# A change to a kernel

A Trainium2 kernel in raw Bass. Each change is traced through the code before it is run; then its result is given, and at the end why.

## The inputs

From the reference program:

~~~python
D_MODEL = 2048
BATCH = 1
SEQ = 256
DEPTH = 1
PLE_DIM = 256
MIX_WIDTH = D_MODEL
HG_KEY = 128
HG_VAL = 128
HG_WIDTH = MIX_WIDTH // 2
HG_HEADS = HG_WIDTH // HG_KEY
ATT_HEAD_DIM = 128
ATT_WIDTH = MIX_WIDTH - HG_WIDTH
ATT_HEADS = ATT_WIDTH // ATT_HEAD_DIM
DILATED_BRANCHES = ((128, 1), (512, 4), (2048, 16))
ATT_BLOCK = 128
CHUNK = 64
D_FF = 5632
CONV_WIDTH = 3
EPS = 1e-6
IN_SIZES = (HG_WIDTH, HG_WIDTH, HG_WIDTH, HG_WIDTH, ATT_WIDTH, ATT_WIDTH, ATT_WIDTH)
IN_COLS = sum(IN_SIZES)
Q_BLOCK = 128
MIX_WIDTH_2 = D_MODEL
DIFF_HEADS = 4
DIFF_QK_DIM = 128
DIFF_V_DIM = 2 * DIFF_QK_DIM
DIFF_WIDTH = DIFF_HEADS * DIFF_V_DIM
GMLP_CHUNK = 128
GMLP_GROUPS = 8
GMLP_GROUP_DIM = 128
GMLP_WIDTH = GMLP_GROUPS * GMLP_GROUP_DIM
IN_DIM = 3 * DIFF_HEADS * 2 * DIFF_QK_DIM // 2 * 2 // 2 * 1 + 0
IN_DIM = 2 * (DIFF_HEADS * 2 * DIFF_QK_DIM) + DIFF_WIDTH + 2 * GMLP_WIDTH
NUM_BUCKETS = 32
MAX_DISTANCE = 128
FFN_HIDDEN = ((8 * D_MODEL // 3 + 255) // 256) * 256
def setup_inputs(seed=0):
    out = dict(first_inputs(seed))
    for name, value in second_inputs(seed + 1).items():
        if name != "x":
            out[name + "_2"] = value
    return out
def setup_inputs(seed=0):
    import zlib
    import numpy as np
    out = dict(_drawn_inputs(seed))
    spreads = {}
    factors = {'conv_b': 2.922,
     'ffn_norm_g_2': 2.906,
     'lambda_q1_2': 5.532,
     'lambda_k2_2': 64.0,
     'subln_g_2': 3.622,
     'gmlp_ln_g_2': 5.632,
     'gmlp_ln_b_2': 23.254,
     'gmlp_b_2': 4.703}
    for name, (base, spread) in spreads.items():
        noise = np.random.default_rng([zlib.crc32(name.encode()), seed]).standard_normal(out[name].shape)
        drawn = base * np.exp(spread * noise) if base else spread * noise
        out[name] = __import__('jax').numpy.asarray(drawn.astype(out[name].dtype))
    for name, factor in factors.items():
        out[name] = (out[name] * factor).astype(out[name].dtype)
    return out
~~~

## The kernel

This version passes the check below. Parts that the changes do not touch are left out, as marked.

~~~python
import itertools
from contextlib import ExitStack
import concourse.bass as bass
import numpy as np
from concourse import mybir
ALU = mybir.AluOpType
ACT = mybir.ActivationFunctionType
AX = mybir.AxisListType
F32 = mybir.dt.float32
F32R = mybir.dt.float32r
U32 = mybir.dt.uint32
P = 128
# ... lines 13 to 17 left out
CH = 2048
# ... lines 19 to 31 left out
HALVES = {"out1": 10, "down1": 36, "down1b": 38, "pg1": 40, "out2": 54, "down2": 80, "down2b": 82, "pg2": 84}
# ... lines 33 to 35 left out
H_AFTER = {"out1": "up", "down1": "pg1", "pg1": "in2", "out2": "glu", "down2": "pg2", "pg2": "out"}
# ... lines 37 to 41 left out
SEVEN = {"down2": (3, 5, 7, 9, 11, 13, 15, 17), "down2b": (3, 5, 7, 9, 11, 13, 15, 17)}
SEVEN_BEFORE = {"down2": 0, "down2b": 8}
# ... lines 44 to 48 left out
PHASES = [("in1", 7, 8, 4), ("out1", 2, 8, 4), ("pe1", 1, 2, 1), ("up", 11, 8, 4), ("down1", 1, 22, 11),
          ("down1b", 1, 22, 11), ("pe2", 1, 2, 1), ("pg1", 2, 8, 4), ("in2", 5, 8, 4), ("out2", 2, 8, 4),
          ("glu", 11, 8, 4), ("down2", 1, 22, 11), ("down2b", 1, 22, 11), ("pg2", 2, 8, 4)]
OUT_PIECES = [(0, 0, 1024), (0, 1024, 1024), (1, 0, 512), (1, 512, 512), (1, 1024, 512)]
FIRST_HALVES = 5
RAW = 4
# ... lines 55 to 69 left out
def in_turn(ph, i):
    return ph == "out2" or ph in ("pg1", "in2", "glu", "pg2") and isinstance(i, int) and i == 0
def stream_plan():
    plan, chunk, group, used = {}, 0, 0, [0] * RAW
    last = [None] * RAW
    for name, iters, body, per in PHASES:
        uses = [len(range(s, body, RAW)) for s in range(RAW)]
        back = [[RAW] * body for _ in range(2)]
        for i in range(iters):
            for j in range(body):
                c = chunk + i * body + j
                if last[j % RAW] is not None:
                    back[min(i, 1)][j] = min(back[min(i, 1)][j], c - last[j % RAW])
                last[j % RAW] = c
        plan[name] = dict(iters=iters, body=body, per=per, chunk=chunk, group=group,
                          used=list(used), uses=uses, back=back)
        chunk += iters * body
        group += 2 * IN1_ROWS if name == "in1" else 0
        used = [u + iters * n for u, n in zip(used, uses)]
    return plan
def two_blocks_program(nc: bass.Bass, t: dict, out: bass.AP):
    plan = stream_plan()
    ctx = ExitStack()
    with ctx:
# ... lines 94 to 96 left out
        def sem(name):
            if name not in sems:
                sems[name] = ctx.enter_context(nc.semaphore(name))
            return sems[name]
        raw = [sb(f"raw{i}", [P, CH]) for i in range(RAW)]
# ... lines 102 to 205 left out
        sums = [xw(4096 + 1536 * n, 1536) for n in range(2)]
        sums_low = [xa_r[:, 4096 + 1536 * n:4096 + 1536 * (n + 1)] for n in range(2)]
        sums_high = {"down2": xa_r[:, 0:1536], "down2b": ff_r[:, 0:1536]}
        form_slots = {"down2": [xw(1536 + 1024 * n, 1024) for n in range(2)], "down2b": [ffw(1536 + 1024 * n, 1024) for n in range(2)]}
        form_factors = {"down2": [xa_r[:, 1536 + 1024 * n:1536 + 1024 * (n + 1)] for n in range(2)],
                        "down2b": [ff_r[:, 1536 + 1024 * n:1536 + 1024 * (n + 1)] for n in range(2)]}
        first_product = {"down2": xw(3584, 512), "down2b": ffw(3584, 512)}
        product_sums = {ph: [form_slots[ph][0][:, 0:512], form_slots[ph][0][:, 512:1024]] for ph in SEVEN}
# ... lines 214 to 221 left out
        def staged_half(blocks, a):
            return blocks.rearrange("p (i a k r) -> p a k i r", i=4, a=2, r=32)[:, a]
        def staged_tile(blocks, k):
            return blocks.rearrange("p (i a k r) -> p k a i r", i=4, a=2, r=32)[:, k]
# ... lines 226 to 264 left out
        def chunk_no(ph, i, j):
            return plan[ph]["chunk"] + i * plan[ph]["body"] + j
        def seven_no(ph, c):
            return SEVEN_BEFORE[ph] + SEVEN[ph].index(c)
        def landed_count(ph, j):
            return (plan[ph]["used"][j % RAW] + j // RAW + 1) * 16
        def iterations(eng, ph, body, peel=0, unroll=False, tail=0):
            n = plan[ph]["iters"]
# ... lines 273 to 282 left out
        def steps(by_iteration):
            return lambda i: by_iteration[i]() if isinstance(i, int) and i in by_iteration else None
# ... lines 285 to 289 left out
        def _(sp):
            def weight(w, k0, nk, c0, n):
                return w.rearrange("(k p) n -> p k n", p=P)[:, k0:k0 + nk, bass.ds(c0, n)]
            def load(ph, i, j, src, peeled=True):
                pl = plan[ph]
                s = j % RAW
                c = chunk_no(ph, i, j)
                if not (ph == "in1" and isinstance(i, int) and i == 0 and j < RAW):
                    back = pl["back"][i > 0][j] if isinstance(i, int) else \
# ... lines 299 to 301 left out
                sp.dma_start(raw[s][:, :].rearrange("p (k n) -> p k n", k=k), src).then_inc(sem(f"raw_landed{s}"), 16)
            def columns(ph, mats, width, kts=KT, at=None, order=None, peel=0, column=None, after=None):
                def body(i):
                    for j in range(plan[ph]["body"]):
                        if at and j in at:
                            at[j](i)
                        if ph == "in1" and isinstance(i, int) and i == 0 and j < RAW:
# ... lines 309 to 323 left out
            def first_weights(j, half, landed):
                sp.dma_start(raw[j][:, 1024 * half:1024 * (half + 1)].rearrange("p (k n) -> p k n", k=2),
# ... lines 326 to 378 left out
            def load_down_row(i):
                sp.wait_ge(sem("up_low"), plan["up"]["iters"])
                load_row("down1", t["ln_ffn_post"])
            def load_final_row(i):
                if i == 0:
                    sp.wait_ge(sem("chunks_multiplied"), plan["pg2"]["chunk"])
# ... lines 385 to 395 left out
            def load_second_p(i):
                sp.wait_ge(sem("up_product"), plan["up"]["iters"])
                sp.wait_ge(sem("p_landed"), 96)
                load_p(2, t["p_2"][0, 0].rearrange("(a p) d -> p a d", p=P))
            def put_away(ph):
                no = int(ph[-1])
                sp.wait_ge(sem("pe_read"), 4 * no)
                sp.dma_start(embeds_dram[no - 1], pe_out[ph]).then_inc(sem("pe_stored"), 16)
# ... lines 404 to 407 left out
            def take_back(ph):
                no = int(ph[-1])
                sp.wait_ge(sem("pe_stored"), 16 * no)
                sp.dma_start(pe_back[ph], embeds_dram[no - 1]).then_inc(sem("pe_loaded"), 16)
            def take_first(i):
                sp.wait_ge(sem("chunks_multiplied"), plan["down1"]["chunk"])
                take_back("pe1")
            def take_second():
                sp.wait_ge(sem("h_ready"), H_READY["pg2"] + 4)
                sp.wait_ge(sem("chunks_multiplied"), plan["pg2"]["chunk"])
# ... lines 418 to 432 left out
            def paired(ph, w, c0, at):
                for j in range(plan[ph]["body"]):
# ... lines 435 to 437 left out
                    if j - 2 in SEVEN[ph]:
                        take_forms(ph, j - 2)
            def put_forms(e):
                first = (e - 1) * 1024
                sp.wait_ge(sem("forms_low"), e)
                sp.dma_start(forms_dram[:, first:first + 1024] if isinstance(e, int) else forms_dram[:, bass.ds(first, 1024)],
                             forms[:, :].bitcast(F32)).then_inc(sem("forms_stored"), 16)
            def take_forms(ph, c):
                n, first = SEVEN[ph].index(c), (c // 2 - 1) * 1024
                sp.wait_ge(sem("forms_stored"), 16 * (c // 2))
                sp.wait_ge(sem("chunks_multiplied"), chunk_no(ph, 0, c - 4) + 1 if n >= 2 else plan[ph]["chunk"])
                sp.dma_start(form_factors[ph][n % 2].bitcast(F32), forms_dram[:, first:first + 1024]).then_inc(sem(f"forms_landed{n % 2}"), 16)
            def put_h(i):
                if isinstance(i, int) and i == 0:
# ... lines 452 to 457 left out
            def take_h(i):
                sp.wait_ge(sem("up_summed1"), plan["up"]["iters"])
                for n in range(3):
                    sp.dma_start(h_parts[n], h_dram[n]).then_inc(sem("h_back"), 16)
            def earlier(f):
                return lambda i: None if isinstance(i, int) and i == 0 else f(i)
# ... lines 464 to 480 left out
            def at_step(n, f):
                return lambda i: f() if isinstance(i, int) and i == n else None
# ... lines 483 to 488 left out
            columns("up", [(t["w_up"][0], 0), (t["w_up"][0], FF)], 512, peel=2,
                    at={1: earlier(lambda i: put_up_blocks(i - 1, 0)), 2: earlier(lambda i: take_up_blocks(i - 1, 0)),
                        5: earlier(lambda i: put_up_blocks(i - 1, 1)), 6: put_h},
                    after=lambda i: put_away("pe1") if isinstance(i, int) and i == 0 else None)
            w = t["w_down"][0]
            columns("down1", [(w, 0), (w, 512)], 1024, kts=FT,
                    at={1: lambda i: put_up_blocks(plan["up"]["iters"] - 1, 0), 2: lambda i: take_up_blocks(plan["up"]["iters"] - 1, 0),
                        5: lambda i: put_up_blocks(plan["up"]["iters"] - 1, 1), 6: lambda i: take_up_blocks(plan["up"]["iters"] - 1, 1),
# ... lines 497 to 564 left out
            def glu_fifth(i):
                if isinstance(i, int) and i == 0:
                    take_h_blocks("glu", 2)
                elif not isinstance(i, int) or i >= 3:
                    put_forms(i - 2)
            columns("glu", [(t["ffn_w1_2"][0], 0), (t["ffn_w3_2"][0], 0)], 512, peel=3,
                    at={4: at_step(0, lambda: put_h_blocks("glu", 2)), 5: glu_fifth,
                        6: lambda i: put_h_blocks("glu", 3) if isinstance(i, int) and i == 0 else put_blocks(i),
                        7: lambda i: take_h_blocks("glu", 3) if isinstance(i, int) and i == 0 else take_blocks(i)})
            w = t["ffn_w2_2"][0]
            paired("down2", w, 0,
                   at={6: lambda: put_blocks(plan["glu"]["iters"]), 7: lambda: take_blocks(plan["glu"]["iters"])})
# ... lines 577 to 583 left out
            for no, (a, c0, n) in enumerate(OUT_PIECES):
                sp.wait_ge(sem("out_rows_too"), no + 1)
# ... lines 586 to 607 left out
        def _(pool):
# ... lines 609 to 636 left out
            pool.wait_ge(sem("modulo_ready"), 2)
            then(pool.memset(count, 1.0))
            then(pool.affine_select(out=count[:, 0:P], in_=count[:, 0:P], compare_op=ALU.is_ge, fill=0.0,
                                    base=1 - P, pattern=[[1, P]], channel_multiplier=1))
            for b in range(3):
                then(pool.tensor_tensor(count[:, b * P:(b + 1) * P], count[:, b * P:(b + 1) * P],
                                        modulo if b else mirrored_modulo, ALU.add))
            then(pool.affine_select(out=count[:, P:S], in_=count[:, P:S], compare_op=ALU.is_ge, fill=0.0,
                                    base=0, pattern=[[1, P]], channel_multiplier=-1))
            pool.affine_select(out=count[:, S:S + P], in_=count[:, S:S + P], compare_op=ALU.is_ge, fill=0.0,
                               base=0, pattern=[[-1, P]], channel_multiplier=1).then_inc(sem("masks_ready"), 1)
            def up_products(i):
                pool.wait_ge(sem("up_gate_ready"), i + 1)
                pool.wait_ge(sem("up_conv1"), i * 8 + 8)
                pool.tensor_tensor(ff_sum[1][:, :, :], ff_out[0][:, :, :], ff_out[1][:, :, :], ALU.mult)\
                    .then_inc(sem("up_product"), 1)
                pool.wait_ge(sem("up_high"), i + 1)
                pool.tensor_tensor(g[:, bass.ds(i * 4, 4), S:2 * S], ff_sum[1][:, :, :],
                                   g[:, bass.ds(i * 4, 4), 0:S].bitcast(F32), ALU.subtract).then_inc(sem("up_low"), 1)
            def form_sums(e):
                if not (isinstance(e, int) and e == FORM_TILES[0]):
                    pool.wait_ge(sem("forms_stored"), (e - 1) * 16)
                of = lambda k, a: staged_tile(staged, k)[:, a]
                s1, s2, s3, s4 = [forms_work[:, 512 + P * n:512 + P * (n + 1)].rearrange("p (i r) -> p i r", r=32) for n in range(4)]
                pool.tensor_tensor(s3, of(2, 0), of(2, 1), ALU.subtract)
                pool.tensor_tensor(s1, of(2, 1), of(3, 1), ALU.add).then_inc(sem("forms_summed"), 1)
                pool.wait_ge(sem("forms_summed"), e * 3 - 2)
                pool.tensor_tensor(s2, s1, of(2, 0), ALU.subtract).then_inc(sem("forms_summed"), 1)
                pool.wait_ge(sem("forms_summed"), e * 3 - 1)
                pool.tensor_tensor(s4, of(3, 0), s2, ALU.subtract).then_inc(sem("forms_summed"), 1)
            def form_lows(e):
                pool.wait_ge(sem("forms_high"), e)
                pool.tensor_tensor(forms[:, 512:1024], forms_work[:, 512:1024], forms[:, 0:512].bitcast(F32), ALU.subtract)\
# ... lines 670 to 675 stand in the diff
                for a in range(2):
                    last = pool.tensor_tensor(in_blocks(g[:, bass.ds(i * 4, 4), S + a * P:S + (a + 1) * P]), staged_half(staged, a),
                                              in_blocks(g[:, bass.ds(i * 4, 4), a * P:(a + 1) * P].bitcast(F32)), ALU.subtract)
# ... lines 679 to 690 stand in the diff
            def high(ph, i, j):
                pl = plan[ph]
                s = j % RAW
                if j >= pl["body"]:
                    s, i, j = j - pl["body"], i + 1, j - pl["body"]
                c = chunk_no(ph, i, j)
                act.wait_ge(sem(f"raw_landed{s}"), (i * pl["uses"][s] + (pl["used"][s] + j // RAW + 1)) * 16)
                if c >= SPLIT if isinstance(c, int) else True:
# ... lines 699 to 708 stand in the diff
                c = chunk_no(ph, i, j)
                act.wait_ge(sem(f"raw_landed{j % RAW}"), (i * pl["uses"][j % RAW] + (pl["used"][j % RAW] + j // RAW + 1)) * 16)
                if c >= SPLIT:
                    act.wait_ge(sem("chunks_multiplied"), c - SPLIT + 1)
                A(w_hi[j % SPLIT][:, 0:1024], raw[j % RAW][:, 0:1024], ACT.Copy).then_inc(sem("first_half_high"), 1)
                A(w_hi[j % SPLIT][:, 1024:2048], raw[j % RAW][:, 1024:2048], ACT.Copy).then_inc(sem("w_hi_ready"), 1)
            def root_table(cell=63):
                A(stat[:, cell:cell + 1], eps[:, 0:1], ACT.Sqrt).then_inc(sem("table_loaded"), 1)
            def token_roots(name):
                at = NORMS[name]
                act.wait_ge(sem("tokens_summed"), NORM_NO[name])
                A(tok[:, at + 10:at + 12], tok[:, at + 8:at + 10], ACT.Sqrt, bias=eps[:, 0:1], scale=1.0 / D)\
                    .then_inc(sem("tokens_rooted"), 1)
            def mixed_square(name, n, gr, chunks, half):
                m = 4 * (name == "down1") + n
                o = square_out[name]
                if n:
                    act.wait_ge(sem("mixed_squared"), 2 * m)
                act.wait_ge(sem("half_multiplied"), half)
                A(o[:, 0:512], bank(2 * gr), ACT.Square, accum_out=sum_at(name, 0, n)).then_inc(sem("mixed_squared"), 1)
                act.wait_ge(sem("chunks_multiplied"), chunks)
                A(o[:, 512:1024], bank(2 * gr + 1), ACT.Square, accum_out=sum_at(name, 1, n)).then_inc(sem("mixed_squared"), 1)
            def row_squares(name, q):
                if q:
                    act.wait_ge(sem("rows_squared"), ROWS_SQUARED[name] + q)
                act.wait_ge(sem("h_ready"), H_READY[name] + q + 1)
                for a in range(2):
                    last = A(square_out[name][:, 512 * a:512 * (a + 1)], row_quad(h_rows, q)[:, a, :], ACT.Square, accum_out=sum_at(name, a, q))
                last.then_inc(sem("rows_squared"), 1)
            def turned_high(ph, q):
                gain, x = FACTORS[ph]
                act.wait_ge(sem("turned"), TURNED[ph] + q + 1)
                src = bank(turn_bank(q), 2)
# ... lines 742 to 758 left out
            def first(f):
                return lambda i: f() if isinstance(i, int) and i == 0 else None
            def stream(ph, at=None, peel=0, unroll=False, tail=0, started=False, late=False):
                at = at or {}
                last = ph == NPH[-1]
                final = (plan[ph]["iters"] - 1, plan[ph]["body"] - 1)
                def body(i):
                    for j in range(plan[ph]["body"]):
                        if not (last and i == plan[ph]["iters"] - 1 and j + SPLIT >= plan[ph]["body"]) \
                                and not (late and (i, j) == final) and not (started and isinstance(i, int) and i == 0 and j == 0):
# ... lines 769 to 773 left out
            act.dma_start(raw[0][:, 0:1024].rearrange("p (k n) -> p k n", k=2),
# ... lines 775 to 784 left out
            def first_high(k, done_):
                c = slice(512 * k, 512 * (k + 1))
                A(w_hi[0][:, c], raw[0][:, c], ACT.Copy).then_inc(sem(done_), 1)
# ... lines 788 to 808 left out
            A(w_hi[1][:, 0:1024], raw[1][:, 0:1024], ACT.Copy).then_inc(sem("first_half_high"), 1)
            x_high_part(6, "factor_high")
            act.wait_ge(sem("raw_landed1"), 16)
            A(w_hi[1][:, 1024:2048], raw[1][:, 1024:2048], ACT.Copy).then_inc(sem("w_hi_ready"), 1)
# ... lines 813 to 837 left out
            def rows(no, dst, gr, f):
                act.wait_ge(sem("chunks_multiplied"), 8 * IN1_ROWS + 4 * no + 4)
# ... lines 840 to 850 left out
            def query_evacuation(no):
                act.wait_ge(sem("chunks_multiplied"), 8 * IN1_ROWS + 4 * no + 4)
                if no:
                    act.wait_ge(sem("blocks_turned"), no)
                for a in range(2):
                    last = A(query_rows[:, a, :], bank(2 * (no % 2) + a), ACT.Copy, scale=tok[:, 4 + a:5 + a])
# ... lines 857 to 921 left out
            def done(ph, i, j):
                return chunk_no(ph, i, j) + 1
# ... lines 924 to 928 left out
            def embed_group(ph, n):
                no = int(ph[-1])
                if n % 2 == 0:
                    act.wait_ge(sem("embed_half"), 2 * (no - 1) + n // 2 + 1)
                else:
                    act.wait_ge(sem("chunks_multiplied"), chunk_no(ph, 0, n // 2) + 1)
# ... lines 935 to 960 left out
            def up_evacuation(i, gr):
                act.wait_ge(sem("chunks_multiplied"), done("up", i, 4 * gr + 3))
                act.wait_ge(sem("up_scale_ready"), 1)
                if isinstance(i, int) and (i, gr) == (0, 0):
# ... lines 965 to 970 left out
            def up_columns(i, gr):
                act.wait_ge(sem("blocks_loaded"), i * 128 + (64 * gr + 64 + 64 * IN1_TURNS))
                if not (isinstance(i, int) and i == 0):
# ... lines 974 to 977 left out
            def affine(ph, gr):
                def f(i):
                    act.wait_ge(sem(f"{ph}_summed{gr}"), i + 1)
                    if not (isinstance(i, int) and i == 0):
# ... lines 982 to 991 left out
            def silu_gate(i):
                act.wait_ge(sem("chunks_multiplied"), done("glu", i, 6 if in_turn("glu", i) else 3))
                act.wait_ge(sem("glu_scale_ready"), 1)
                if not (isinstance(i, int) and i == 0):
# ... lines 996 to 1007 left out
            def earlier_glu(i):
                if not (isinstance(i, int) and i == 0):
# ... lines 1010 to 1013 left out
            def glu_sixth(i):
                if isinstance(i, int) and i == 0:
                    silu_gate(0)
                elif not isinstance(i, int) or i - 1 in FORM_TILES:
                    form_high(i - 1)
            def earlier(f, n=1):
                return lambda i: None if isinstance(i, int) and i < n else f(i - n)
# ... lines 1021 to 1031 left out
            ups = plan["up"]["iters"]
# ... lines 1033 to 1055 left out
            def sigmoid(ph, n):
                act.wait_ge(sem("chunks_multiplied"), done(ph, n // 2, 6 + n if in_turn(ph, n // 2) else 4 * (n % 2) + 3))
# ... lines 1058 to 1071 left out
            def map_evacuation(n):
                act.wait_ge(sem("chunks_multiplied"), done("in2", n // 2, 6 + n if n < 2 else 4 * (n % 2) + 3))
# ... lines 1074 to 1079 left out
            def unit_gelu(gr):
                act.wait_ge(sem("chunks_multiplied"), done("in2", 4, 4 * gr + 3))
# ... lines 1082 to 1092 left out
            def gate_gelu(gr):
                act.wait_ge(sem("chunks_multiplied"), done("in2", 2, 4 * gr + 3))
# ... lines 1095 to 1099 left out
            def diff_values(gr):
                act.wait_ge(sem("chunks_multiplied"), done("in2", 3, 4 * gr + 3))
# ... lines 1102 to 1160 left out
                0: steps({0: lambda: factor_high(0), 1: lambda: row_squares("glu", 1)}),
                2: steps({1: lambda: staged_high("glu", 0)}),
                3: steps({0: lambda: factor_high(1)}),
                4: steps({1: lambda: staged_high("glu", 1)}),
                7: steps({0: lambda: row_squares("glu", 0), 1: lambda: row_squares("glu", 2)})})
            stream("glu", {0: first(lambda: row_squares("glu", 3)),
                           1: first(lambda: (token_roots("glu"), staged_high("glu", 2))), 2: earlier_glu,
                           3: lambda i: staged_high("glu", 3) if isinstance(i, int) and i == 0 else silu_gate(i),
                           6: glu_sixth}, peel=2, tail=1)
            glus = plan["glu"]["iters"]
            def copy_first_product(ph):
                act.wait_ge(sem("chunks_multiplied"), chunk_no(ph, 0, SEVEN[ph][-1]) + 1)
                A(first_product[ph], bank(4), ACT.Copy).then_inc(sem("first_product"), 1)
            stream("down2", unroll=True, at={
                2: lambda i: glu_high(glus - 1),
                SEVEN["down2"][-1]: lambda i: copy_first_product("down2")})
            stream("down2b", unroll=True, at={
                6: lambda i: staged_high("pg2", 0),
                10: lambda i: staged_high("pg2", 1),
                SEVEN["down2b"][-1]: lambda i: copy_first_product("down2b")})
# ... lines 1181 to 1207 left out
            act.wait_ge(sem("chunks_multiplied"), done("pg2", 1, 7))
# ... lines 1209 to 1216 left out
        def _(pe):
# ... lines 1218 to 1254 left out
            def group_free(ph, i, gr):
# ... lines 1256 to 1268 left out
                elif ph == "up" and isinstance(i, int) and i == 0:
# ... lines 1270 to 1272 left out
                elif ph == "down1":
                    pe.wait_ge(sem("up_rows"), plan["up"]["iters"] * 2 + (gr - 1))
                elif ph == "glu" and isinstance(i, int) and i == 0:
                    pe.wait_ge(sem("h_ready"), H_READY["glu"] + 3 + gr)
                elif ph in ("glu", "down2"):
                    n = plan["glu"]["iters"] if ph == "down2" else i
# ... lines 1279 to 1297 left out
            def last_chunks(x, gr, i, j0):
# ... lines 1299 to 1307 left out
                pe.wait_ge(sem("w_lo_ready"), chunk_no(NPH[-1], i, j0 + 1) + 1)
                part_of(j0 + 1, 0, 2, 2).then_inc(sem("half_multiplied"), 1)
                part_of(j0, 1, 0, 4).then_inc(sem("chunks_multiplied"), 1)
                part_of(j0 + 1, 1, 0, 4).then_inc(sem("chunks_multiplied"), 1)
            def stream(ph, x, ready=None, order=None, at=None, middle=None, tail=0, peel=0, unroll=False, inside=None):
                pl = plan[ph]
                per = pl["per"]
                name, base = ready
                def body(i):
                    for j in range(pl["body"]):
# ... lines 1318 to 1329 left out
                        else:
                            pe.wait_ge(sem("w_lo_ready"), chunk_no(ph, i, j) + 1)
# ... lines 1332 to 1334 left out
                        begun = isinstance(i, int) and i == 0
                        rows = ph != "in1" or i >= IN1_ROWS
                        if opening:
# ... lines 1338 to 1348 left out
                            last.then_inc(sem("chunks_multiplied"), 1)
                            continue
                        if ph == NPH[-1] and i == pl["iters"] - 1 and j >= pl["body"] - 2:
# ... lines 1352 to 1374 left out
                        last.then_inc(sem("chunks_multiplied"), 1)
# ... lines 1376 to 1380 left out
            def eight_products(ph, j, hi, lo):
                for gr in range(2):
                    if j == 0:
                        group_free(ph, 0, gr)
                    for a in range(2):
                        for k in range(2):
                            x = g[:, 2 * j + k, :]
                            c = slice((2 * k + gr) * 512, (2 * k + gr + 1) * 512)
                            last = three(2 * gr + a, x[:, a * P:(a + 1) * P], x[:, S + a * P:S + (a + 1) * P], hi[:, c], lo[:, c],
                                         j == 0 and k == 0, j == plan[ph]["body"] - 1 and k == 1)
                        if j == plan[ph]["body"] - 1 and gr != a:
                            last.then_inc(sem("half_multiplied"), 1)
                return last
            def seven_products(ph, j, hi, lo):
                no, n = seven_no(ph, j), SEVEN[ph].index(j)
                begin, end = n == 0, j == SEVEN[ph][-1]
# ... lines 1397 to 1400 left out
                if begin and no:
# ... lines 1402 to 1407 left out
                pe.wait_ge(sem("sums_low"), no + 1)
                hi, lo = sums_high[ph], sums_low[no % 2]
# ... lines 1410 to 1412 left out
            def landed_forms(ph, n):
                before = len(range(n % 2, len(SEVEN["down2"]), 2)) if ph == "down2b" else 0
                return 16 * (before + n // 2 + 1)
            def paired(ph, name):
                for j in range(plan[ph]["body"]):
                    pe.wait_ge(sem(name), j // 2 + 1)
                    pe.wait_ge(sem("w_lo_ready"), chunk_no(ph, 0, j) + 1)
                    products = seven_products if j in SEVEN[ph] else eight_products
                    products(ph, j, w_hi[j % SPLIT][:, :], w_lo[j % SPLIT][:, :]).then_inc(sem("chunks_multiplied"), 1)
            def embedding(ph, after, turned):
                no = int(ph[-1])
                pe.wait_ge(sem("p_ready"), no)
                for j in range(2):
                    pe.wait_ge(sem("w_lo_ready"), chunk_no(ph, 0, j) + 1)
                    hi = w_hi[j][:, :].rearrange("p (k n) -> p k n", k=2)
                    lo = w_lo[j][:, :].rearrange("p (k n) -> p k n", k=2)
                    for c in range(2):
                        if j:
                            pe.wait_ge(sem("pe_read"), 4 * (no - 1) + c + 1)
# ... lines 1432 to 1441 left out
                    last.then_inc(sem("chunks_multiplied"), 1)
# ... lines 1443 to 1497 left out
            def in_runs(z, hd, a):
                blocks = gw(z + 1024 * (hd // 4), 1024).rearrange("p (i a k r) -> p k a i r", i=4, a=2, r=32)[:, hd % 4]
                return blocks[:, a] if a < 2 else blocks
# ... lines 1501 to 1638 left out
            paired("down2", "glu_low")
# ... lines 1640 to 1642 left out
        def _(dve):
# ... lines 1644 to 1649 left out
            def low(ph, i, j):
                pl = plan[ph]
                if j >= pl["body"]:
                    i, j = i + 1, j - pl["body"]
                dve.wait_ge(sem("w_hi_ready"), chunk_no(ph, i, j) + 1)
                V.tensor_tensor(w_lo[j % SPLIT][:, :], raw[j % RAW][:, :], w_hi[j % SPLIT][:, :].bitcast(F32),
                                ALU.subtract).then_inc(sem("w_lo_ready"), 1)
            def low_halves(ph, i, j, no):
                s = j % RAW
                dve.wait_ge(sem("first_half_high"), no)
                V.tensor_tensor(w_lo[j % SPLIT][:, 0:1024], raw[s][:, 0:1024], w_hi[j % SPLIT][:, 0:1024].bitcast(F32),
                                ALU.subtract).then_inc(sem("first_half_low"), 1)
                dve.wait_ge(sem("w_hi_ready"), chunk_no(ph, i, j) + 1)
                V.tensor_tensor(w_lo[j % SPLIT][:, 1024:2048], raw[s][:, 1024:2048], w_hi[j % SPLIT][:, 1024:2048].bitcast(F32),
                                ALU.subtract).then_inc(sem("w_lo_ready"), 1)
# ... lines 1665 to 1722 left out
            def staged_low(ph, q):
# ... lines 1724 to 1726 left out
                if gain is None:
                    for a in range(2):
                        last = V.tensor_tensor(in_blocks(x[:, 4 * q:4 * q + 4, S + a * P:S + (a + 1) * P]), staged_half(h_staged[ph][q], a),
                                               in_blocks(x[:, 4 * q:4 * q + 4, a * P:(a + 1) * P].bitcast(F32)), ALU.subtract)
                else:
                    for k, a in itertools.product(range(4), range(2)):
                        xk = x[:, 4 * q + k, :].rearrange("p (b a i r) -> p b a i r", b=2, a=2, r=32)
                        last = V.scalar_tensor_tensor(xk[:, 1, a], staged_tile(h_staged[ph][q], k)[:, a], c_of(gain, 4 * q + k, 1),
                                                      xk[:, 0, a].bitcast(F32), ALU.mult, ALU.subtract)
                last.then_inc(sem("factor_ready"), 1)
            def gained_low(x, q, src, gain):
                highs[0] += 1
                dve.wait_ge(sem("factor_high"), highs[0])
                for k in range(4):
                    last = V.scalar_tensor_tensor(x[:, 4 * q + k, S:2 * S], src[:, k, :], c_of(gain, 4 * q + k, 1),
                                                  x[:, 4 * q + k, 0:S].bitcast(F32), ALU.mult, ALU.subtract)
                last.then_inc(sem("factor_ready"), 1)
            def low_part(x, q, src):
                highs[0] += 1
                dve.wait_ge(sem("factor_high"), highs[0])
                V.tensor_tensor(x[:, 4 * q:4 * q + 4, S:2 * S], src, x[:, 4 * q:4 * q + 4, 0:S].bitcast(F32),
                                ALU.subtract).then_inc(sem("factor_ready"), 1)
            def first(f):
                return lambda i: f() if isinstance(i, int) and i == 0 else None
            def stream(ph, evac=None, peel=0, at=None, unroll=False, tail=0, started=False, before=None, early=False):
                pl = plan[ph]
# ... lines 1753 to 1755 left out
                def skipped(i, j):
                    late = {"out1": 1, "down1b": 1}.get(ph, 0)
                    return isinstance(i, int) and (i == pl["iters"] - 1 and j >= pl["body"] - late
                                                   or started and i == 0 and j == 0)
                def begun(i, j):
                    return ph == "in1" and isinstance(i, int) and i == 0 and j < 2
                def body(i):
                    for j in range(pl["body"]):
# ... lines 1764 to 1766 left out
                        if early and q == per - 1:
                            dve.wait_ge(sem("chunks_multiplied"), chunk_no(ph, i, j) + 1)
                            evac(i, gr)
                        if not (last and i == pl["iters"] - 1 and j + SPLIT >= pl["body"]):
                            if last and (i, j + SPLIT) == (pl["iters"] - 1, pl["body"] - 1):
# ... lines 1772 to 1776 left out
                        if evac and not early and q == per - 1 and not (last and (i, j) == (pl["iters"] - 1, pl["body"] - 1)):
                            dve.wait_ge(sem("chunks_multiplied"), chunk_no(ph, i, j) + 1)
# ... lines 1779 to 1782 left out
            def slab(ap, i, gr):
                if isinstance(i, int):
# ... lines 1785 to 1799 left out
            def x_low_part(k0, done_):
                for k in (k0, k0 + 1):
                    last = V.scalar_tensor_tensor(xa[:, k, S:2 * S], bank(4, 4)[:, k * S:(k + 1) * S], c_of("ln_mix_pre", k, 1),
                                                  xa[:, k, 0:S].bitcast(F32), ALU.mult, ALU.subtract)
                last.then_inc(sem(done_), 1)
            def first_difference(k, no, ready, done_):
                c = slice(512 * k, 512 * (k + 1))
                dve.wait_ge(sem(ready), no)
                V.tensor_tensor(w_lo[0][:, c], raw[0][:, c], w_hi[0][:, c].bitcast(F32), ALU.subtract).then_inc(sem(done_), 1)
# ... lines 1809 to 1819 left out
            V.tensor_tensor(w_lo[1][:, 0:1024], raw[1][:, 0:1024], w_hi[1][:, 0:1024].bitcast(F32), ALU.subtract)\
# ... lines 1821 to 1824 left out
            V.tensor_tensor(w_lo[1][:, 1024:2048], raw[1][:, 1024:2048], w_hi[1][:, 1024:2048].bitcast(F32), ALU.subtract)\
# ... lines 1826 to 1835 left out
            def x_scale():
# ... lines 1837 to 1841 left out
                V.tensor_tensor(lb[:, 0:8], c_of("lb_logits", 0, 8), c_of("lb_logits", 0, 8), ALU.subtract).then_inc(sem("lb_centered"), 1)
# ... lines 1843 to 1850 left out
            def lower_bounds():
# ... lines 1852 to 1854 left out
                then(V.tensor_tensor(lb[:, 0:8], lb[:, 8:16], lb[:, 8:16], ALU.subtract))
# ... lines 1856 to 1867 left out
            def turn_queries(no):
                dve.wait_ge(sem("rows_read"), no + 1)
                if no:
                    dve.wait_ge(sem("blocks_stored"), 16 * no)
# ... lines 1872 to 1884 left out
            def late_queries():
                dve.wait_ge(sem("chunks_multiplied"), 16)
# ... lines 1887 to 1915 left out
            def relative(l):
# ... lines 1917 to 1921 left out
                if l == 0:
                    d, bc = by_chunk(level_half(0, 0)), by_chunk(b)
                    end = lambda c: bc[:, :, c, CHUNK - 1:CHUNK].broadcast_to([P, HH, CHUNK])
                    sums = suffix.rearrange("p (n c) t -> p n c t", c=2)
                    total = lambda c: sums[:, :, c, CHUNK:CHUNK + 1].broadcast_to([P, HH, CHUNK])
                    dm = by_chunk(level_half(0, 1))
                    V.tensor_tensor(d[:, :, 0, :], end(0), bc[:, :, 0, :], ALU.subtract)
                    V.tensor_tensor(dm[:, :, 0, :], total(0), sums[:, :, 0, 0:CHUNK], ALU.subtract)
                    V.tensor_tensor(dm[:, :, 1, :], total(1), sums[:, :, 1, 0:CHUNK], ALU.subtract)
                    then(V.tensor_tensor(d[:, :, 1, :], end(1), bc[:, :, 1, :], ALU.subtract))
# ... lines 1932 to 1938 left out
                V.tensor_tensor(early, ref, b1, ALU.subtract)
                if m == CHUNK:
                    V.tensor_copy(late, b2)
                    mirrored = by_chunk(level_half(l, 1))
                    sums = suffix.rearrange("p (n c) t -> p n c t", c=2)
                    V.tensor_copy(mirrored[:, :, 1, :], sums[:, :, 1, 0:CHUNK])
                    V.tensor_tensor(mirrored[:, :, 0, :], sums[:, :, 0, CHUNK:CHUNK + 1].broadcast_to([P, HH, CHUNK]),
                                    sums[:, :, 0, 0:CHUNK], ALU.subtract).then_inc(sem("level_rel"), 1)
                    return
                V.tensor_tensor(late, b2, ref, ALU.subtract)
# ... lines 1949 to 1951 left out
                V.tensor_tensor(block_half(chunks, m, 1), s_early, ref, ALU.subtract)
                V.tensor_tensor(block_half(chunks, m, 0), ref, s_late, ALU.subtract).then_inc(sem("level_rel"), 1)
# ... lines 1954 to 2067 left out
            def embed_parts(n):
                dve.wait_ge(sem("p_high"), n)
                for a in range(2):
                    last = V.tensor_tensor(in_blocks(p_x[:, :, S + a * P:S + (a + 1) * P]), staged_half(p_in[n - 1], a),
                                           in_blocks(p_x[:, :, a * P:(a + 1) * P].bitcast(F32)), ALU.subtract)
# ... lines 2073 to 2101 left out
            def turn_up(i, gr):
                dve.wait_ge(sem("up_rows"), i * 2 + (gr + 1))
                if isinstance(i, int) and (i, gr) == (0, 0):
# ... lines 2105 to 2119 left out
            def earlier_tap(gr, tap):
                return lambda i: None if isinstance(i, int) and i == 0 else convolve(i - 1, gr, tap)
# ... lines 2122 to 2124 left out
            ups = plan["up"]["iters"]
# ... lines 2126 to 2155 left out
            then(V.tensor_tensor(lam[:, 4:5], lam[:, 3:4], lam[:, 2:3], ALU.subtract))
# ... lines 2157 to 2224 left out
            def diff_low(q):
# ... lines 2226 to 2228 left out
                for k in range(4):
                    last = V.scalar_tensor_tensor(g[:, 4 * q + k, S:2 * S], bank(4 + 2 * q, 2)[:, k * S:(k + 1) * S],
                                                  c_of("subln_g_2", k % 2, 1), g[:, 4 * q + k, 0:S].bitcast(F32), ALU.mult, ALU.subtract)
# ... lines 2232 to 2252 left out
                23: lambda: map_sums(1, d1, 24),
                24: lambda: (map_sums(2, d0, 16), map_inverses(), normalized(d1, 40, S)),
                25: lambda: (gate_mean(), normalized(d0, 32, P), difference(d0), difference(d1).then_inc(sem("diff_probs"), 1)),
                26: standardize,
                27: gate_gain,
                28: gate_shift,
                30: add_bias,
                34: normed_diff,
                37: lambda: diff_low(0),
                38: lambda: (diff_low(1), factor_product(0))}))
            def add_rows(ph, n, gr):
                hq = row_quad(h_rows, n)
                V.tensor_tensor(hq, hq, halves_of(bank(2 * gr, 2)), ALU.add).then_inc(sem("h_ready"), 1)
            stream("out2", lambda i, gr: add_rows("out2", 2 * i + gr, gr), unroll=True, early=True,
                   at={0: steps({0: lambda: factor_low(0)}), 2: steps({0: lambda: factor_product(1), 1: lambda: staged_low("glu", 0)}),
                       3: steps({0: lambda: factor_low(1)}), 4: steps({1: lambda: staged_low("glu", 1)}),
                       6: lambda i: turn_h("glu", 2 * i), 7: lambda i: turn_h("glu", 2 * i + 1)})
            def glu_product(i, gr):
                if gr == 0:
                    return
                dve.wait_ge(sem("glu_gate_ready"), i + 1)
                dve.wait_ge(sem("blocks_turned"), i + BEFORE_GLU)
                for a in range(2):
                    last = V.scalar_tensor_tensor(glu_rows[:, a, :], bank(2 + a), tok[:, NORMS["glu"] + 12 + a:NORMS["glu"] + 13 + a],
                                                  glu_gate[:, a, :], ALU.mult, ALU.mult)
                last.then_inc(sem("glu_product"), 1)
                dve.wait_ge(sem("glu_product"), i + 1)
                if not (isinstance(i, int) and i == 0):
                    dve.wait_ge(sem("glu_low"), i)
                dve.wait_ge(sem("blocks_stored"), i * 16 + 16 * BEFORE_GLU)
                for a in range(2):
                    last = V.transpose(block_columns(block_turned, a), glu_rows[:, a, :].rearrange("p (k j c) -> p k j c", k=4, c=32))
                last.then_inc(sem("blocks_turned"), 1)
# ... lines 2286 to 2304 stand in the diff
                dve.wait_ge(sem("sums_high"), no + 1)
                V.tensor_tensor(sums_low[no % 2], sums[no % 2], sums_high[ph].bitcast(F32), ALU.subtract).then_inc(sem("sums_low"), 1)
            def block_of(n, a):
                return h_rows[:, a, 512 * n:512 * (n + 1)]
            def merge_products(ph, n):
                dve.wait_ge(sem("first_product"), 1 + n // 2)
                u, u3 = product_sums[ph]
                V.tensor_tensor(block_of(n, 0), block_of(n, 0), first_product[ph], ALU.add)
                then(V.tensor_tensor(u, first_product[ph], bank(6), ALU.add))
                V.tensor_tensor(u3, u, bank(7), ALU.add)
                then(V.tensor_tensor(u, u, bank(5), ALU.add))
            def add_products(ph, n):
                u, u3 = product_sums[ph]
                V.tensor_tensor(block_of(n + 1, 0), block_of(n + 1, 0), u, ALU.add)
                V.tensor_tensor(block_of(n, 1), block_of(n, 1), u3, ALU.add)
                then(V.tensor_tensor(block_of(n + 1, 1), block_of(n + 1, 1), u3, ALU.add))
                V.tensor_tensor(block_of(n + 1, 1), block_of(n + 1, 1), bank(5), ALU.add).then_inc(sem("products_read"), 1)
                dve.wait_ge(sem("products_read"), 1 + n // 2)
            def add_pair(ph, n):
                dve.wait_ge(sem("half_multiplied"), HALVES[ph] + 1)
                for gr in range(2):
                    if gr:
                        dve.wait_ge(sem("chunks_multiplied"), chunk_no(ph, 0, plan[ph]["body"]))
                    hq = row_quad(h_rows, n + gr)
                    V.tensor_tensor(hq, hq, halves_of(bank(2 * gr, 2)), ALU.add).then_inc(sem("h_ready"), 1)
            def paired(ph, n, at):
                done_at = SEVEN[ph][-1]
                for j in range(plan[ph]["body"]):
                    if j == plan[ph]["body"] - 1:
                        add_pair(ph, n)
# ... lines 2335 to 2346 stand in the diff
                        add_products(ph, n)
                    if j in at:
                        at[j]()
            paired("down2", 0, {})
            paired("down2b", 2, {3: lambda: turn_h("pg2", 0), 6: lambda: staged_low("pg2", 0), 7: lambda: turn_h("pg2", 1),
                                 10: lambda: staged_low("pg2", 1), 21: lambda: (turn_h("pg2", 2), turn_h("pg2", 3))})
            def final_gain(n):
                dve.wait_ge(sem("h_ready"), H_READY["out"] + n + 1)
                if n == 0:
                    dve.wait_ge(sem("gain_row_landed"), 16 * GAIN_ROW_NO["out"])
                gain = gain_row["out"][:, 512 * n:512 * (n + 1)].rearrange("p (o c) -> p o c", o=1).broadcast_to([P, 2, 512])
                return V.tensor_tensor(row_quad(final_rows, n), row_quad(h_rows, n), gain, ALU.mult)
            stream("pg2", lambda i, gr: gate("pg2", 2 * i + gr) if (i, gr) != (1, 1) else None,
                   at={0: steps({1: lambda: final_gain(0)}), 2: steps({1: lambda: final_gain(1)}),
                       1: steps({0: lambda: staged_low("pg2", 2)}), 3: steps({0: lambda: staged_low("pg2", 3)}), 6: steps({1: lambda: final_gain(2)})}, unroll=True)
            at = NORMS["out"]
            for a in range(2):
                dve.wait_ge(sem("last_sigmoid"), a + 1)
                g3 = sigmoids["pg2"][1][:, 512 * a:512 * (a + 1)]
                then(V.tensor_tensor(g3, g3, pe_rows["pe2"][3][:, 512 * a:512 * (a + 1)], ALU.mult))
                hq = row_quad(h_rows, 3)[:, a, :]
                V.tensor_tensor(hq, hq, g3, ALU.add).then_inc(sem("last_added"), 1)
                dve.wait_ge(sem("last_added"), a + 1)
                V.tensor_tensor(row_quad(final_rows, 3)[:, a, :], hq, gain_row["out"][:, 1536:2048], ALU.mult)\
                    .then_inc(sem("final_gained"), 1)
                dve.wait_ge(sem("rows_squared"), ROWS_SQUARED["out"] + 3)
                dve.wait_ge(sem("last_squared"), a + 1)
                V.tensor_reduce(tok[:, at + 8 + a:at + 9 + a], tok[:, at + 4 * a:at + 4 * a + 4], AX.X, ALU.add)\
                    .then_inc(sem("tokens_summed"), 1)
                dve.wait_ge(sem("tokens_rooted"), NORM_NO["out"] + a)
                dve.wait_ge(sem("final_gained"), a + 1)
                V.reciprocal(tok[:, at + 12 + a:at + 13 + a], tok[:, at + 10 + a:at + 11 + a]).then_inc(sem("out_scale_ready"), 1)
                dve.wait_ge(sem("out_scale_ready"), a + 1)
# ... lines 2380 to 2403 left out
~~~

## The check

Each version is built for the chip and then run in the instruction-level simulator with its race detector on. The run must end, and the outputs must be finite and agree with the reference within bounds. A version can fail by a data race, a semaphore race, a deadlock, NaN or inf, wrong values, a read of memory that it has not written, or a refusal by the build. The simulator fills memory that was never written with NaN and refuses most reads of bytes that still belong to an earlier tile.

## Change 1, to the kernel above

~~~diff
--- before.py
+++ after.py
@@ -670,6 +670,8 @@
                     .then_inc(sem("forms_low"), 1)
             def glu_lows(i):
                 formed = not isinstance(i, int) or i in FORM_TILES
+                if isinstance(i, int) and i == plan["glu"]["iters"] - 1:
+                    early_sums("down2", SEVEN["down2"][0])
                 pool.wait_ge(sem("glu_high"), i + 1)
                 if formed:
                     form_sums(i)
@@ -679,12 +681,23 @@
                 last.then_inc(sem("glu_low"), 1)
                 if formed:
                     form_lows(i)
+            def early_sums(ph, c):
+                no = seven_no(ph, c)
+                pool.wait_ge(sem(f"raw_landed{c % RAW}"), landed_count(ph, c))
+                n = SEVEN[ph].index(c)
+                pool.wait_ge(sem("chunks_multiplied"), chunk_no(ph, 0, c - 4) + 1 if n >= 2 else plan[ph]["chunk"])
+                blocks = raw[c % RAW][:, :].rearrange("p (k b n) -> p b k n", k=2, b=2)
+                pool.tensor_tensor(sums[no % 2][:, 0:1024].rearrange("p (k n) -> p k n", k=2), blocks[:, 1],
+                                raw[c % RAW][:, 0:1024].rearrange("p (k n) -> p k n", k=2), ALU.subtract).then_inc(sem("early_sums"), 1)
             iterations(pool, "up", up_products)
             pool.wait_ge(sem("bias_landed"), 64)
             pool.memset(bias[0:CHUNK, :, S - CHUNK:S], NEG).then_inc(sem("bias_masked"), 1)
             pool.wait_ge(sem("ws_landed"), 16)
             pool.memset(ws_in[0:CHUNK, :, CHUNK:P], 0.0).then_inc(sem("ws_masked"), 1)
             iterations(pool, "glu", glu_lows, peel=2, tail=2)
+            for ph in SEVEN:
+                for c in SEVEN[ph][ph == "down2":]:
+                    early_sums(ph, c)
         @block.scalar
         def _(act):
             A = nc.scalar.activation
@@ -699,10 +712,10 @@
                     act.wait_ge(sem("chunks_multiplied"), c - SPLIT + 1)
                 seven = ph in SEVEN and i == 0 and j in SEVEN[ph]
                 if seven:
-                    act.wait_ge(sem("sums"), 3 * seven_no(ph, j) + 2)
+                    act.wait_ge(sem("sums"), 2 * seven_no(ph, j) + 1)
                 A(w_hi[j % SPLIT][:, :], raw[s][:, :], ACT.Copy).then_inc(sem("w_hi_ready"), 1)
                 if seven:
-                    act.wait_ge(sem("sums"), 3 * seven_no(ph, j) + 3)
+                    act.wait_ge(sem("sums"), 2 * seven_no(ph, j) + 2)
                     A(sums_high[ph], sums[seven_no(ph, j) % 2], ACT.Copy).then_inc(sem("sums_high"), 1)
             def high_halves(ph, i, j):
                 pl = plan[ph]
@@ -2286,19 +2299,11 @@
             stream("glu", glu_product, peel=1,
                    at={0: first(lambda: row_sums("glu")), 1: first(lambda: (norm_scale("glu"), staged_low("glu", 2))),
                        3: first(lambda: staged_low("glu", 3))})
-            def early_sums(ph, c):
-                no = seven_no(ph, c)
-                dve.wait_ge(sem(f"raw_landed{c % RAW}"), landed_count(ph, c))
-                n = SEVEN[ph].index(c)
-                dve.wait_ge(sem("chunks_multiplied"), chunk_no(ph, 0, c - 4) + 1 if n >= 2 else plan[ph]["chunk"])
-                blocks = raw[c % RAW][:, :].rearrange("p (k b n) -> p b k n", k=2, b=2)
-                V.tensor_tensor(sums[no % 2][:, 0:1024].rearrange("p (k n) -> p k n", k=2), blocks[:, 1],
-                                raw[c % RAW][:, 0:1024].rearrange("p (k n) -> p k n", k=2), ALU.subtract).then_inc(sem("sums"), 1)
             def late_sums(ph, c):
                 no, r, t_ = seven_no(ph, c), raw[c % RAW], sums[seven_no(ph, c) % 2]
-                dve.wait_ge(sem("sums"), 3 * no + 1)
+                dve.wait_ge(sem("early_sums"), no + 1)
                 V.tensor_tensor(r[:, 512:1024], r[:, 1536:2048], t_[:, 0:512], ALU.subtract).then_inc(sem("sums"), 1)
-                dve.wait_ge(sem("sums"), 3 * no + 2)
+                dve.wait_ge(sem("sums"), 2 * no + 1)
                 V.tensor_tensor(t_[:, 1024:1536], r[:, 1024:1536], r[:, 512:1024], ALU.subtract).then_inc(sem("sums"), 1)
             def low_sums(ph, c):
                 no = seven_no(ph, c)
@@ -2335,12 +2340,8 @@
                     low(ph, 0, j + SPLIT)
                     if j + SPLIT in SEVEN[ph]:
                         low_sums(ph, j + SPLIT)
-                    if j == 0:
-                        early_sums(ph, 3)
                     if j + 3 in SEVEN[ph]:
                         late_sums(ph, j + 3)
-                    if j + 4 in SEVEN[ph] and j:
-                        early_sums(ph, j + 4)
                     if j == done_at:
                         merge_products(ph, n)
                     if j == done_at + 1:
~~~

### Trace

1. Hunks, in order.
 - `glu_lows`: adds `early_sums("down2", 3)` for the last `i`, ahead of `pool.wait_ge(sem("glu_high"), i + 1)`.
 - `early_sums` is now defined on pool. It reads `raw[c % RAW]`, writes `sums[no % 2][:, 0:1024]` and increments a new semaphore `early_sums`.
 - After the glu loop, pool runs the other early sums: 7 for down2, 8 for down2b.
 - ACT `high`: the waits on `sums` go from 3no+2 and 3no+3 to 2no+1 and 2no+2.
 - DVE: `early_sums` goes. `late_sums` waits `early_sums` >= no+1, then `sums` >= 2no+1.
 - DVE `paired`: both calls of `early_sums` go.

2. Counting `sums`. Per seven-chunk, `late_sums` now increments it twice, and the removed operation was the third increment. For no=0: the first write of `r[:, 512:1024]` gives 1 and `t_[:, 1024:1536]` gives 2. ACT waits 1 before `A(w_hi...)` and 2 before `sums_high`. For no=7: 15 and 16. For no=15: 31 and 32. All increments come from DVE in queue order, so each value has one meaning. No other printed line names `sum("sums")` under that spelling; to correct the spelling, the name is `sem("sums")`, and the count stands.

3. Counting `early_sums`. Does pool produce them in the order of `no`? In the glu tail c=3 gives 1. `SEVEN[ph][ph == "down2":]` is a slice from True, that is from 1, for down2: 5, 7, ... 17 give 2 to 8. For down2b the slice starts at 0: 3 to 17 give 9 to 16. DVE calls `late_sums` at j+3 in SEVEN, so j=0 wants 1, j=2 wants 2, j=14 wants 8, then 9 to 16 in down2b. They match. This needs `i` to be an int at iteration 10; the loop is called with `tail=2`. The body of `iterations` is left out, but the same int test on `i` serves `FORM_TILES` there.

4. Is the operand legal on GpSimd? `raw` is an SBUF tensor and `sums` lies in `xw(4096...)`, the xa buffer in SBUF, so no PSUM is touched. `"p (k b n) -> p b k n"` with k=2, b=2 gives [128, 2, 512] from `blocks[:, 1]`, against [128, 2, 512] on the other input and the output. Pool already runs ALU.subtract on fp32. The Trainium skill's SBUF page says that a DVE instruction with two SBUF inputs and a GpSimd instruction that reads SBUF exclude one another; that costs time only.

5. What is SPLIT, whose line is left out? `w_hi[1]` is used, so it is at least 2. In DVE `paired`, `low_sums(ph, j + SPLIT)` stands before `late_sums(ph, j + 3)`, and `low_sums` waits on `sums_high`, which follows that chunk's late sums. A value of 3 would have hung the earlier kernel. So SPLIT is 2.

6. Could pool stall on c=3 before `glu_high`? The wait is `raw_landed3` for down2 chunk 3 and `chunks_multiplied >= plan["down2"]["chunk"]`, all glu chunks. PE's glu chunks do not need tile 10's lows. DVE's `glu_product(10)` wants `glu_low` >= 10, which `glu_lows(9)` has already given. SP loads down2 j=3 into the slot that glu j=7 used, with nothing from tile 10's lows before it: `put_blocks` is at j=6. So the stall ends.

7. Does the reverse order hang? ACT at j=1 runs `high` for chunk 3 and waits `sums` >= 1, from DVE's `late_sums(3)` at j=0, from pool's first early sum. That early sum precedes pool's `glu_high` wait, while ACT does `glu_high(10)` only at j=2. Had the early sum stood after that wait, this would be a cycle; as placed, it is open.

8. The second early sum, c=5, does come after `glu_lows(10)`. The chain backwards: DVE `late_sums(5)` at j=2 <- pool early 5 <- `glu_lows(10)` <- ACT `glu_high(10)` at j=2 <- `take_blocks` on SP at j=7 <- `put_blocks` at j=6 and the load of chunk 6. Chunk 6 replaces chunk 2, whose low DVE did at j=0 and which PE multiplies with `glu_low` >= 2. ACT's `high` for chunk 4 at j=2 needs chunk 4 landed and chunk 2 multiplied. ACT first needs early sum 2 at j=3, by `high` of chunk 5 (`sums` >= 3), after its `glu_high`. SP's `take_forms` of chunk 3 at j=5 wants forms and all glu chunks only. No link returns to DVE past j=2. The exact load wait is in left-out lines; `back` is 4 here.

9. A middle trip: pool c=7, n=2, waits chunk 3 multiplied. PE chunk 3 needs `sums_low` >= 1 (DVE at j=1) and forms. DVE asks for early sum 3 at j=4, after `low(5)` and `low_sums(5)` at j=3. Nothing circular. The turn to down2b: c=3 there, n=0, waits for all of down2; DVE's `late_sums` for it is at j=0 of down2b, after its `add_pair` at down2 j=21, which itself needs no early sum 9. The last, c=17 of down2b, waits chunk 13.

10. Data races on raw. Pool now reads on another engine what DVE overwrites in `r[:, 512:1024]`; the wait `sem("early_sums"), no + 1` orders it, and passes on pool's `raw_landed` wait to DVE. Does SP's reload wait long enough? Chunk c's w_hi waits on late sums, w_lo on w_hi, the products on w_lo; all follow the pool read. The same chain keeps the next landing increment behind pool's `raw_landed` wait, so that count cannot be met by a mixture.

11. Races on `sums`. Slot no%2 was last read by PE as `sums_low` in chunk c-4, and by ACT and DVE before that; pool waits chunk c-4 multiplied. For n<2 in down2b the whole of down2 is waited for. DVE's write of `t_[:, 1024:1536]` formerly relied on its own wait; it now inherits pool's through `early_sums`. For down2's c=5, n=1, slot 1, all glu products are waited for, and pool waits that itself.

12. What lay at columns 4096 to 7168 of xa before? The choice of xa as the glu operand is in left-out lines; the waits for all glu chunks are the same as those DVE used, and writes that fed PE are ordered through PE's own waits. Writes by DVE alone into that region after them are not printed. After down2b the pg2 parts 2 and 3 are staged in the pg2 stream, behind `chunks_multiplied`.

13. Pool neighbours. Consecutive early sums write different slots, no pool instruction reads another's output across partitions, and each core keeps its 16 partitions, so the Trainium skill's GPSIMD warning about cores running ahead finds no cross-core read here.

14. Weighing. The riskiest new access is pool's read of raw for c=3 and c=5 around the last `glu_high` wait; the first is closed by its position before `pool.wait_ge(sem("glu_high"), i + 1)`, the second by ACT doing `glu_high` at j=2 before `high` of chunk 5. Counts, slots and orders agree. The forecast is that the version passes; the residue is the unseen loop helper and load wait.

Verdict before the run: it passes the check (chance of passing: 86 in 100).

### Result

The version passed the check. It also gave the right result on a Trainium2 chip.

## Why change 1 passed

A near version deadlocked:

~~~text
DeadlockException: Deadlock detected!
simulate(): machine quiescent with 56 timeline(s) still parked — deadlock:
  core 0 I-1015: parked on SemWait { wait: SyncWait { sync_type: semaphore, id: 113, ant_name: Some("w_lo_ready"), wait_mode: sem_ge_imm, wait_value: Some(372), wait_reg: None }, receive_overhead_ns: 0 }
  core 0 I-12881: parked on SemWait { wait: SyncWait { sync_type: semaphore, id: 164, ant_name: Some("early_sums"), wait_mode: sem_ge_imm, wait_value: Some(1), wait_reg: None }, receive_overhead_ns: 7 }
[cut]
~~~

From that version to this one:

~~~diff
--- before.py
+++ after.py
@@ -671,4 +671,6 @@
             def glu_lows(i):
                 formed = not isinstance(i, int) or i in FORM_TILES
+                if isinstance(i, int) and i == plan["glu"]["iters"] - 1:
+                    early_sums("down2", SEVEN["down2"][0])
                 pool.wait_ge(sem("glu_high"), i + 1)
                 if formed:
@@ -695,5 +697,5 @@
             iterations(pool, "glu", glu_lows, peel=2, tail=2)
             for ph in SEVEN:
-                for c in SEVEN[ph]:
+                for c in SEVEN[ph][ph == "down2":]:
                     early_sums(ph, c)
         @block.scalar
~~~

The risk is the first sum on Pool, chunk 3 of `down2`. DVE asks for it at j=0, in `late_sums`, with `dve.wait_ge(sem("early_sums"), no + 1)`. ACT asks at j=1, where `high` of chunk 3 waits `sums` >= 1, and only at j=2 does it run `glu_high(glus - 1)`, which Pool's last `glu_lows` waits for. The line that keeps this open is `early_sums("down2", SEVEN["down2"][0])`, placed before `pool.wait_ge(sem("glu_high"), i + 1)`.

The near version lacked that call and ran every sum after the glu loop. So Pool waited for ACT, ACT for DVE, and DVE for Pool. Its message fits: `early_sums` parked at 1 is DVE's first request. By the phase table `down2` begins at chunk 368, so `w_lo_ready` at 372 is a wait for the `low` of chunk 3; DVE had issued `low` of chunk 2 (371) and stopped in the same j=0. The ACT and Pool waits fall in the cut part and are likely.

The second sum may follow the last `glu_lows`: ACT first needs it at j=3, past its `glu_high`. The slice `SEVEN[ph][ph == "down2":]` avoids a repeat of chunk 3. The rule is code order on in-order queues.

The trace in hindsight. The forecast was right. Step 7 decided it: the cycle it predicted for a first sum placed after the `glu_high` wait is the near version's deadlock. Recounted: `sums` runs 1, 2 for the first chunk and 31, 32 for the last; `early_sums` reaches 8 in `down2` and 16 in `down2b`; the last chunk waits for chunk 13. Step 3 rested on the unseen body of `iterations`, step 8 on an unseen load wait, step 12 on the unseen earlier use of the xa columns. The run settles steps 3 and 8 as regards hanging, and the race detector and the chip's right result support step 12 without showing the lines.

To carry over. When an operation moves to another engine's in-order queue, list the waits ahead of it there, and check that the engines which meet those waits do not first need the moved result; do this for the first use and the second separately.
